# A change to a kernel

A Trainium2 kernel in raw Bass. Each change is traced through the code before it is run; then its result is given, and at the end why.

## The inputs

From the reference program:

~~~python
D_MODEL = 1024
BATCH = 1
SEQ = 256
DEPTH = 2
DEC_BATCH = 1
DEC_SEQ = 32
PAST_LEN = 128
CHUNK = 64
Q_BLOCK = 128
HEAD_DIM = 64
ROPE_THETA = 10000.0
N_HEADS_A = 4
N_KV_A = 2
WINDOW_A = 128
N_HEADS_B = 4
N_IDX_HEADS = 4
IDX_DIM = 64
TOPK_MAX = 256
N_HEADS_C = 4
N_HEADS_D = 4
Q_LORA = 256
KV_LORA = 128
NOPE_DIM = 64
ROPE_DIM = 32
V_DIM_D = 64
D_MIX = (N_HEADS_A + N_HEADS_B + N_HEADS_C) * HEAD_DIM + N_HEADS_D * V_DIM_D
D_FF = 2816
DN_ALPHA = (2 * DEPTH) ** 0.25
DN_BETA = (8 * DEPTH) ** -0.25
LN_EPS = 1e-5
RMS_EPS = 1e-6
IN_SPLITS = (
    N_HEADS_A * HEAD_DIM, N_KV_A * HEAD_DIM, N_KV_A * HEAD_DIM,
    N_HEADS_B * HEAD_DIM, HEAD_DIM, HEAD_DIM,
    N_IDX_HEADS * IDX_DIM, IDX_DIM, N_IDX_HEADS,
    N_HEADS_C * HEAD_DIM, N_HEADS_C * HEAD_DIM, N_HEADS_C * HEAD_DIM,
    Q_LORA, KV_LORA, ROPE_DIM,
)
D_IN = sum(IN_SPLITS)
kernel_name = 'hybrid_streaming_encoder_step'
_drawn_inputs = setup_inputs
def setup_inputs(seed: int = 0) -> dict:
    key = jax.random.key(seed)
    ks = jax.random.split(key, 24)
    def nrm(k, shape, scale):
        return jax.random.normal(k, shape, jnp.float32) * scale
    win = min(WINDOW_A, PAST_LEN)
    return {
        'x_prompt': nrm(ks[0], (BATCH, SEQ, D_MODEL), 1.0),
        'x_sample': nrm(ks[1], (DEC_BATCH, DEC_SEQ, D_MODEL), 1.0),
        'cache_a_k': nrm(ks[2], (DEPTH, DEC_BATCH, win, N_KV_A, HEAD_DIM), 1.0),
        'cache_a_v': nrm(ks[3], (DEPTH, DEC_BATCH, win, N_KV_A, HEAD_DIM), 1.0),
        'cache_b_k': nrm(ks[4], (DEPTH, DEC_BATCH, PAST_LEN, HEAD_DIM), 1.0),
        'cache_b_v': nrm(ks[5], (DEPTH, DEC_BATCH, PAST_LEN, HEAD_DIM), 1.0),
        'cache_b_kidx': nrm(ks[6], (DEPTH, DEC_BATCH, PAST_LEN, IDX_DIM), 1.0),
        'cache_c_k': nrm(ks[7], (DEPTH, DEC_BATCH, PAST_LEN, N_HEADS_C, HEAD_DIM), 1.0),
        'cache_c_v': nrm(ks[8], (DEPTH, DEC_BATCH, PAST_LEN, N_HEADS_C, HEAD_DIM), 1.0),
        'cache_d_ckv': nrm(ks[9], (DEPTH, DEC_BATCH, PAST_LEN, KV_LORA), 1.0),
        'cache_d_krope': nrm(ks[10], (DEPTH, DEC_BATCH, PAST_LEN, ROPE_DIM), 1.0),
        'ln_g': 1.0 + nrm(ks[11], (DEPTH, 3, D_MODEL), 0.02),
        'ln_b': nrm(ks[12], (DEPTH, 3, D_MODEL), 0.02),
        'ffn_gate': nrm(ks[13], (DEPTH, 2, D_MODEL, D_FF), D_MODEL ** -0.5),
        'ffn_up': nrm(ks[14], (DEPTH, 2, D_MODEL, D_FF), D_MODEL ** -0.5),
        'ffn_down': nrm(ks[15], (DEPTH, 2, D_FF, D_MODEL), DN_BETA * D_FF ** -0.5),
        'w_in': nrm(ks[16], (DEPTH, D_MODEL, D_IN), D_MODEL ** -0.5),
        'attn_sinks': nrm(ks[17], (DEPTH, N_HEADS_A), 0.5),
        'g_cq': 1.0 + nrm(ks[18], (DEPTH, Q_LORA), 0.02),
        'g_ckv': 1.0 + nrm(ks[19], (DEPTH, KV_LORA), 0.02),
        'w_uq': nrm(ks[20], (DEPTH, Q_LORA, N_HEADS_D * (NOPE_DIM + ROPE_DIM)), Q_LORA ** -0.5),
        'w_ukv': nrm(ks[21], (DEPTH, KV_LORA, N_HEADS_D * (NOPE_DIM + V_DIM_D)), KV_LORA ** -0.5),
        'w_o': nrm(ks[22], (DEPTH, D_MIX, D_MODEL), DN_BETA * D_MIX ** -0.5),
    }
def setup_inputs(seed=0):
    import zlib
    import numpy as np
    out = dict(_drawn_inputs(seed))
    spreads = {}
    factors = {'cache_c_k': 4.801,
     'cache_d_krope': 3.36,
     'attn_sinks': 54.134,
     'g_cq': 8.0,
     'g_ckv': 2.867}
    for name, (base, spread) in spreads.items():
        noise = np.random.default_rng([zlib.crc32(name.encode()), seed]).standard_normal(out[name].shape)
        drawn = base * np.exp(spread * noise) if base else spread * noise
        out[name] = __import__('jax').numpy.asarray(drawn.astype(out[name].dtype))
    for name, factor in factors.items():
        out[name] = (out[name] * factor).astype(out[name].dtype)
    return out
~~~

## The kernel

This version passes the check below. Parts that the changes do not touch are left out, as marked.

~~~python
from contextlib import ExitStack
import concourse.bass as bass
from concourse import mybir
ALU = mybir.AluOpType
ACT = mybir.ActivationFunctionType
F32 = mybir.dt.float32
F32R = mybir.dt.float32r
BF16 = mybir.dt.bfloat16
AX_X = mybir.AxisListType.X
P = 128
DEPTH = 2
D_MODEL, D_FF = 1024, 2816
SEQ, DEC, PAST = 256, 32, 128
TOK = SEQ + DEC
KEYS = TOK + PAST
# ... lines 16 to 21 left out
V_TOK = 484
# ... lines 23 to 65 left out
QI, QB, QA, QC = 0, 2, 4, 6
KI, KB, KA, CKV, KC, KR = 0, 1, 2, 3, 4, 6
FM_TILES = ((0, 1), (2, 3), (4, 5), (6, 7), (8, 9), (10, 11), (12,), (13,), (14,))
TILES, PAIRS = 15, 6
T_QI, T_KK, T_KA, T_KC, T_QC, T_QA, T_CQ, T_CKV, T_QB = 0, 2, 3, 4, 6, 8, 10, 12, 13
ROPES = ((T_QI, QI), (T_KK, None), (T_QA, QA), (T_QB, QB))
ROPED = 5
RUN = ("C", "A", "B", "D")
SOFT = ("A", "B", "D")
SCORES_AT = (2, 0, 4)
T_BANK = ((4, 5, 2, 3), (0, 1, 4, 5), (0, 1, 4, 5))
WO_ROW = {"A": 0, "B": 1, "C": 2, "D": 3}
D_SWAP = 1
TM_BANK = (2, 3, 6)
PV_BANK = (0, 4, 2, 0)
WO_PARTS = (("C", "A"), ("B", "D"))
SLOT = {"A": lambda h: h, "C": lambda h: h, "B": lambda h: 2 * (h % 2) + h // 2, "D": lambda h: 2 * (h % 2) + h // 2}
def tile_bank(t):
    return (0, 1, 4, 5, 7, 2)[t] if t < 6 else 7 - t % 2
def encoder_program(nc, weights, x_in, ln_gb, rms_g, sinks, k_cache, v_cache, tables, mats, masks, kr_tables,
                    out_y, out_k, out_ka, out_v, out_vs, out_va):
    ctx = ExitStack()
    with ctx:
# ... lines 89 to 99 left out
        raw, _ = sb("raw", [P, NRAW, CH])
        w_high, _ = sb("w_high", [P, NSPLIT, CH], F32R)
        w_low, _ = sb("w_low", [P, NSPLIT, CH], F32R)
        hT, _ = sb("hT", [P, KD, TOK])
        x_high, _ = sb("x_high", [P, KD, TOK], F32R)
        x_low, _ = sb("x_low", [P, KD, TOK], F32R)
        z_at = at[0]
        z, _ = sb("z", [P, KD, TOK])
        rope_x, e = sb("rope_x", [P, 2, 2, TOK], offset=z_at)
        rope_a, e = sb("rope_a", [P, 2, TOK], offset=e)
        rope_b, e = sb("rope_b", [P, 2, TOK], offset=e)
        tab, _ = sb("tab", [P, 2, 2, TOK])
        mat, _ = sb("mat", [P, 7, P])
        kr_tab, _ = sb("kr_tab", [P, 2, 3, 16])
        msk, _ = sb("msk", [P, 1024], BF16)
        gb, _ = sb("gb", [P, DEPTH, 3, 2, KD])
        rg, _ = sb("rg", [P, DEPTH, 3])
        snk, _ = sb("snk", [P, DEPTH, 9])
        eps, _ = sb("eps", [P, 1])
        c_z, _ = sb("c_z", [P, 4, 448], offset=at[0])
        oc_high, e = sb("oc_high", [P, 2, TOK], F32R, offset=at[0])
        oc_low, _ = sb("oc_low", [P, 2, TOK], F32R, offset=e)
        zsq, _ = sb("zsq", [P, 2, TOK])
        zsum, _ = sb("zsum", [P, 2, TOK])
        zsqsum, _ = sb("zsqsum", [P, 2, TOK])
        rstd, _ = sb("rstd", [P, TOK])
        msq, _ = sb("msq", [P, TOK])
        var, _ = sb("var", [P, TOK])
        qs, _ = sb("qs", [P, 2, P])
# ... lines 129 to 138 left out
        qT, e = sb("qT", [P, 8, TOK], offset=phase_at)
        kT, e = sb("kT", [P, 7, KEYS], offset=e)
# ... lines 141 to 152 left out
        c_high, _ = sb("c_high", [P, 4, 448], F32R, offset=e)
        prob, e = sb("prob", [P, 2, 1792], offset=e)
        c_low, _ = sb("c_low", [P, 4, 448], F32R, offset=e)
        probT, e = sb("probT", [P, 1792], offset=e)
# ... lines 157 to 166 left out
        ps = ctx.enter_context(nc.psum_tensor("ps", [P, 8, 512], F32))
# ... lines 168 to 175 left out
        m_blk0, m_a1, m_c1 = msk[:, 0:128], msk[:, 128:384], msk[:, 384:640]
        m_strict, id_bf = msk[:, 640:896], msk[:, 896:1024]
        rep_bf, _ = sb("rep_bf", [32, P], BF16, offset=max(ends))
        later_r, _ = sb("later_r", [P, P], F32R, offset=max(ends) + 256)
        def sem(name):
            return ctx.enter_context(nc.semaphore(name))
# ... lines 182 to 209 left out
        msq_ready, var_ready = sem("msq_ready"), sem("var_ready")
        rstd_ready = sem("rstd_ready")
        centered, norm_ready = sem("centered"), sem("norm_ready")
        last_centered = sem("last_centered")
# ... lines 214 to 220 stand in the diff
        latent_squared, latent_summed = sem("latent_squared"), sem("latent_summed")
        latent_rstd_ready, latent_ready = sem("latent_rstd_ready"), sem("latent_ready")
        latent_high_ready, latent_low_ready = sem("latent_high_ready"), sem("latent_low_ready")
        d_projected = sem("d_projected")
        d_copied = sem("d_copied")
        logits_ready, relu_ready, scored = sem("logits_ready"), sem("relu_ready"), sem("scored")
        topk_done = sem("topk_done")
        scores_ready, max_ready, sink_ready = sem("scores_ready"), sem("max_ready"), sem("sink_ready")
        exp1_ready, exp_ready, probs_ready = sem("exp1_ready"), sem("exp_ready"), sem("probs_ready")
        transposed = sem("transposed")
        t_copied_act, t_copied_dve = sem("t_copied_act"), sem("t_copied_dve")
# ... lines 232 to 250 left out
        def turned(r):
# ... lines 252 to 276 left out
        def c_parts(h):
            return c_z[:, h, 0:256], c_z[:, h, 288:416], c_z[:, h, 256:288], c_z[0:32, h, 416:448]
# ... lines 279 to 286 left out
        def _(sp):
# ... lines 288 to 297 left out
            def turn_rows(l, r):
                sp.wait_ge(proj_copied, TILES * l + ROPES[r][0] + 2)
                if r == 2:
                    sp.wait_ge(scored, 3 * l + 1)
                if r == 3:
                    sp.wait_ge(roped, ROPED * l + 3)
# ... lines 304 to 336 left out
        def _(pool):
# ... lines 338 to 343 left out
            def link(ins):
                links[0] += 1
                ins.then_inc(pool_link, 1)
                pool.wait_ge(pool_link, links[0])
# ... lines 348 to 355 left out
            def low(l, local):
# ... lines 357 to 360 left out
                for i in range(4):
                    n = slice(512 * i, 512 * i + 512)
                    ins = pool.tensor_tensor(wl[:, n], r[:, n], wh[:, n].bitcast(F32), ALU.subtract)
                ins.then_inc(low_ready, 1)
            for l in range(DEPTH):
                square_sums(3 * l)
                pool.wait_ge(chunk_used, l * LAYER_CHUNKS + FFN_CHUNKS)
                pool.dma_start(kT[:, :, TOK:KEYS], k_cache[l]).then_inc(cache_landed, 16)
# ... lines 369 to 376 left out
                pool.wait_ge(proj_copied, TILES * l + T_CKV + 1)
                pool.wait_ge(kr_copied, l + 1)
                pool.wait_ge(rows_turned[1], turned_count(l, 3))
                pool.dma_start(out_k[l, :, 0:KR, :], kT[:, 0:KR, 0:TOK]).then_inc(stored, 16)
# ... lines 381 to 383 left out
                pool.dma_start(out_k[l, 64:96, KR, :], kT[64:96, KR, 0:TOK]).then_inc(stored, 16)
                low(l, WO_AT + 3)
                pool.dma_start(out_ka[l], kT[:, KA, TOK + 32:KEYS]).then_inc(stored, 16)
# ... lines 387 to 390 left out
        def _(pe):
            links = [0]
            def link(mm):
                links[0] += 1
                mm.then_inc(pe_link, 1)
                pe.wait_ge(pe_link, links[0])
# ... lines 397 to 526 left out
            def head(h):
                return slice(64 * (h % 2), 64 * (h % 2) + 64)
# ... lines 529 to 537 left out
            def indexer_second_block(l):
                pe.wait_ge(k_shared, 2 * l + 1)
                pe.wait_ge(roped, ROPED * l + 2)
# ... lines 541 to 561 left out
            def chunks(bank, lo, hi, n):
                return ps[:, bank, lo:hi].rearrange("p (i c k) -> p i c k", i=2, c=n)
            def masked(parts):
                for out, m in parts:
                    first = [P, 2] + list(m.shape[1:])
                    m = m.rearrange("p (o k) -> p o k", o=1) if len(m.shape) == 2 else \
                        m.rearrange("p (o c) k -> p o c k", o=1)
                    yield out, m.to_broadcast(first)
            def scores(s, slots, hidden1, hidden0, samples):
                b1, b0 = SCORES_AT[s], SCORES_AT[s] + 2
                for i in range(2):
                    for g in range(2):
                        q, k = slots[2 * g + i]
                        pe.matmul(ps[:, b1 + g, 256 * i:256 * i + 256], q[:, 128:256], k[:, 0:256],
                                  start=(i == 0), stop=False, skip_group_check=True)
                for i in range(2):
                    for g in range(2):
                        q, k = slots[2 * g + i]
                        pe.matmul(ps[:, b0 + g, 128 * i:128 * i + 128], q[:, 0:128], k[:, 0:128],
                                  start=(i == 0), stop=False, skip_group_check=True)
                for out, m in masked([(hidden1[0](b1 + g), hidden1[1]) for g in range(2)]):
                    mm = pe.matmul(out, id_bf, m, start=False, stop=True, skip_group_check=True)
                mm.then_inc(scores_ready, 1)
                for out, m in masked([(hidden0[0](b0 + g), hidden0[1]) for g in range(2)]):
                    mm = pe.matmul(out, id_bf, m, start=False, stop=True, skip_group_check=True)
                if SOFT[s] == "B":
                    pe.matmul(ps[:, b0, 256:416], rep_bf[:, :], hide_b[0:32, 384:544], start=False, stop=False,
                              skip_group_check=True)
                q, k = samples
                pe.matmul(ps[:, b0, 256:384], q, k[:, TOK:KEYS], start=False, stop=True, skip_group_check=True)
                mm = pe.matmul(ps[:, b0, 384:416], q, k[:, SEQ:TOK], start=False, stop=True, skip_group_check=True)
# ... lines 593 to 623 stand in the diff
                            rows = 32 * (2 * g + i)
                            mm = pe.matmul(ps[rows:rows + 32, b0, lo:hi], q[:, SEQ:TOK], k[:, keys],
                                           start=False, stop=last, skip_group_check=True)
                mm.then_inc(scores_ready, 1)
            def bcast(m, n):
# ... lines 629 to 647 left out
            def values(name, h):
                if name == "D":
                    c = slice(64 * h, 64 * h + 64)
                    return v_d[:, 0, c], v_d[:, 1, c], v_d[:, 3, c], v_d[0:32, 2, c]
                c = {"A": V_A + 64 * (h // 2), "B": V_B, "C": V_C + 64 * h}[name]
                c = slice(c, c + 64)
                return v_tok[:, 0, c], v_tok[:, 1, c], v_past[:, c], v_tok[0:32, 2, c]
# ... lines 655 to 679 stand in the diff
                    for h, o in enumerate(outs):
                        v = values(name, h)[2 if past else 3]
                        if name == "C":
                            w = c_parts(h)[2 if past else 3]
                        else:
                            rows, at_ = (P, 1536) if past else (32, 1664)
                            w = probT[0:rows, at_ + 32 * slot[h]:at_ + 32 * slot[h] + 32]
                        mm = pe.matmul(o[:, 256:288], v, w, start=past, stop=not past, skip_group_check=True)
                mm.then_inc(weighted_ready, 1)
            def halves(q0, k0, shared):
                return [(qT[head(g), q0 + i, :], kT[head(g), k0 if shared else k0 + i, :])
# ... lines 691 to 693 left out
            def last_chunk(bank):
                return chunks(bank, 0, 512, 4)[:, :, 3, :]
            def second_chunk(bank):
                return chunks(bank, 0, 256, 2)[:, :, 1, :]
            window_hidden = (window, m_a1.rearrange("p (c k) -> p c k", c=4)[:, ::3, :])
            last_hidden = (last_chunk, m_c1[:, 192:256])
            second_hidden = (second_chunk, m_blk0[:, 64:128])
# ... lines 701 to 703 left out
            def out_projection(l, local, side, bank, rows, tiles=(0, 1)):
# ... lines 705 to 707 left out
                pe.wait_ge(o_low_ready, 4 * l + RUN.index(names[rows[-1] // 2]) + 1)
                for k in rows:
# ... lines 710 to 713 left out
                return mm
            def c_scores(l):
                pe.wait_ge(values_copied, 3 * (l + 1))
                pe.wait_ge(proj_copied, TILES * l + T_QC + 2)
# ... lines 718 to 738 stand in the diff
                    for h in range(4):
                        if h % 2 == 0:
                            pe.wait_ge(ready, 2 * l + h // 2 + 1)
                        pe.matmul(ps[:, 2 + h, 0:448], later_r[:, :], part[:, h, :], start=False, stop=False,
# ... lines 743 to 747 left out
            def mixer(l):
# ... lines 749 to 751 left out
                def first_pair(k):
# ... lines 753 to 756 left out
                    outs = [ps[:, tile_bank(t), 0:TOK] for t in FM_TILES[1]]
                    for j, out in enumerate(outs):
# ... lines 759 to 761 left out
                    for j, out in enumerate(outs):
# ... lines 763 to 767 left out
                def token_major(k):
# ... lines 769 to 773 left out
                    for b in range(2):
                        out, toks = ps[:, TM_BANK[b], 0:V_TOK], slice(128 * b, 128 * b + 128)
# ... lines 776 to 780 left out
                def sample_tokens():
                    pe.wait_ge(h_ready, KD * event)
                    for k in range(KD):
                        w = chunk(TM_AT + k // 4)[0].rearrange("p (k n) -> p k n", k=4)[:, k % 4, :]
                        rows = slice(32 * (k % 4), 32 * (k % 4) + 32)
# ... lines 786 to 788 left out
                def project_tile(i, j):
# ... lines 790 to 795 left out
                    if t > 5:
                        pe.wait_ge(proj_copied, TILES * l + t - 1)
# ... lines 798 to 804 left out
                def after_tile(t):
# ... lines 806 to 817 left out
                    if t == 12:
                        pe.wait_ge(c_weights_ready, l + 1)
                        pe.wait_ge(roped, ROPED * l + 3)
# ... lines 821 to 848 left out
                def d_queries(j, bank):
                    for k in range(2):
                        last = three(ps[:, bank, 0:TOK], uqh[:, k, j * P:(j + 1) * P], uql[:, k, j * P:(j + 1) * P],
                                     cq_high[:, k, :], cq_low[:, k, :], k == 0, k == 1)
                    return last
                def d_values(bank):
                    for half in range(2):
                        lo, rows = ((0, 128), (128, 128), (256, 32), (288, 128))[2 * (bank - 4) + half]
                        xh, xl = ckv_high[:, lo:lo + rows], ckv_low[:, lo:lo + rows]
                        out = ps[0:rows, bank, 256 * half:256 * half + 256]
                        pe.matmul(out, xh, ukh[:, 256:512], start=True, stop=False, skip_group_check=True)
                        pe.matmul(out, xl, ukh[:, 256:512], start=False, stop=False, skip_group_check=True)
                        last = pe.matmul(out, xh, ukl[:, 256:512], start=False, stop=True, skip_group_check=True)
# ... lines 862 to 873 stand in the diff
                pe.wait_ge(latent_low_ready, 2 * l + 2)
                for j in range(2):
                    mm = three(ps[:, 6 + j, 0:KEYS], ukh[:, j * P:(j + 1) * P], ukl[:, j * P:(j + 1) * P],
                               ckv_high[:, :], ckv_low[:, :], True, True)
                mm.then_inc(d_projected, 1)
# ... lines 879 to 888 stand in the diff
                out_projection(l, WO_AT, 0, 0, BOTH).then_inc(part_ready, 1)
                pe.wait_ge(exp_ready, 3 * l + 2)
                out_projection(l, WO_AT, 1, 2, BOTH).then_inc(chunk_used, 1)
                transposes(l, 1)
# ... lines 893 to 919 left out
        def _(act):
            links = [0]
            def link(ins):
                links[0] += 1
                ins.then_inc(act_link, 1)
                act.wait_ge(act_link, links[0])
# ... lines 926 to 930 left out
            def high_part(c, m=0):
# ... lines 932 to 935 left out
                act.activation(wh, r, ACT.Copy).then_inc(high_ready, 1)
            def ffn(l, i):
                f, base = 2 * l + i, l * LAYER_CHUNKS + (FFN0_AT, FFN1_AT)[i]
                def high(t, m=0):
                    act.wait_ge(gated_ready, TURN * m + (f * KF + t + 1))
                    act.activation(hidden(hid_high, t, m), gated[:, t % 2, :], ACT.Copy).then_inc(hid_high_ready, 1)
# ... lines 942 to 1010 left out
            def norm(n):
# ... lines 1012 to 1014 left out
                act.activation(minus_mean[:, :], stat_banks(n)[0], ACT.Copy, scale=-1.0 / D_MODEL).then_inc(mean_copied, 1)
# ... lines 1016 to 1036 left out
            def softmax(l, s, scale):
                b1, b0 = SCORES_AT[s], SCORES_AT[s] + 2
# ... lines 1039 to 1053 left out
            def copy_t(l, s):
                for g in ((0, 1, 2) if s == 0 else (0, 2)):
# ... lines 1056 to 1058 left out
                    act.activation(probT[:, 512 * g:512 * g + 512], ps[:, T_BANK[s][g], :], ACT.Copy).then_inc(t_copied_act, 1)
            def out_high(l, run):
                act.wait_ge(weighted_ready, 4 * l + run + 1)
                act.activation(o_halves(RUN[run])[0], ps[:, PV_BANK[run]:PV_BANK[run] + 2, 0:TOK],
                               ACT.Copy).then_inc(o_high_ready, 1)
            def mixer(l):
# ... lines 1065 to 1071 left out
                def copy(dst, t, scale=1.0):
                    finished(t)
                    act.activation(dst, ps[:, tile_bank(t), 0:TOK], ACT.Copy, scale=scale).then_inc(proj_copied, 1)
# ... lines 1075 to 1077 left out
                def to_rope(r, j):
                    if r >= 2:
                        act.wait_ge(roped, ROPED * l + r - 1)
# ... lines 1081 to 1090 left out
                for j in range(2):
                    act.activation(rope_x[:, 0, j, :], silu_g[:, j, :], ACT.Identity,
                                   bias=shift[:, j, 1:2]).then_inc(proj_copied, 1)
# ... lines 1094 to 1097 left out
                for b in (1, 0):
                    act.activation(v_tok[:, b, :], ps[:, TM_BANK[b], 0:V_TOK], ACT.Copy).then_inc(values_copied, 1)
                act.wait_ge(v_parts_ready, l + 1)
                act.activation(v_parts, ps[:, TM_BANK[2], 0:V_TOK], ACT.Copy).then_inc(v_parts_copied, 1)
                act.wait_ge(roped, ROPED * l + 2)
                act.activation(kT[64:128, KI, 0:TOK], kT[0:64, KI, 0:TOK], ACT.Copy).then_inc(k_shared, 1)
                act.activation(kT[0:64, KB, 0:TOK], kT[64:128, KB, 0:TOK], ACT.Copy).then_inc(k_shared, 1)
# ... lines 1105 to 1110 left out
                act.activation(v_tok[0:32, 2, :], ps[0:32, TM_BANK[2], 0:V_TOK], ACT.Copy).then_inc(values_copied, 1)
# ... lines 1112 to 1119 left out
                act.activation(kT[:, KR, 0:TOK], ps[:, 3, 0:TOK], ACT.Copy).then_inc(kr_copied, 1)
# ... lines 1121 to 1126 left out
                link(act.activation(c_z[:, :, :], c_z[:, :, :], ACT.Exp, scale=-1.0))
                act.activation(c_z[:, :, :], c_z[:, :, :], ACT.Ln, bias=1.0).then_inc(c_log_ready, 1)
                to_rope(2, 1)
                for half in range(2):
                    act.wait_ge(softplus_ready, 2 * l + half + 1)
                    act.activation(c_high[:, 2 * half:2 * half + 2, :], c_z[:, 2 * half:2 * half + 2, :],
                                   ACT.Copy).then_inc(c_high_ready, 1)
# ... lines 1134 to 1144 left out
                act.activation(cq_high[:, :, :], cq_x[:, :, :], ACT.Copy).then_inc(latent_high_ready, 1)
                out_high(l, 0)
                squared(ckv_sq, T_CKV).then_inc(latent_squared, 1)
                copy(kT[:, CKV, 0:TOK], T_CKV)
# ... lines 1149 to 1153 left out
                act.wait_ge(latent_ready, 2 * l + 2)
                act.wait_ge(cache_landed, 32 * (l + 1))
                act.activation(ckv_high[:, :], kT[:, CKV, :], ACT.Copy).then_inc(latent_high_ready, 1)
                act.wait_ge(d_projected, 4 * l + 1)
                act.activation(qn[:, :, :], ps[:, 0:2, 0:TOK], ACT.Copy).then_inc(d_copied, 1)
# ... lines 1159 to 1165 stand in the diff
                act.wait_ge(d_projected, 4 * l + 3)
                act.activation(kn[:, :, :], ps[:, 6:8, 0:KEYS], ACT.Copy).then_inc(d_copied, 1)
                act.wait_ge(d_projected, 4 * (l + 1))
                act.activation(v_d[:, 0:2, :], ps[:, 4, :], ACT.Copy)
                act.wait_ge(chunk_used, base + MIX_CHUNKS)
                act.activation(v_d[0:32, 2, :], ps[0:32, 5, 0:256], ACT.Copy)
                act.activation(v_d[:, 3, :], ps[:, 5, 256:512], ACT.Copy).then_inc(d_copied, 1)
# ... lines 1173 to 1187 left out
            for pair in range(4):
                act.wait_ge(first_landed[pair], 16)
                act.activation(first_part(w_high[:, 0, :], pair), first_part(raw[:, 0, :], pair),
                               ACT.Copy).then_inc(first_high if pair < 3 else high_ready, 1)
                act.wait_ge(x_landed[pair], 16)
                for j in (2 * pair, 2 * pair + 1):
                    act.activation(x_high[:, j, :], hT[:, j, :], ACT.Copy).then_inc(x_high_ready, 1)
            for pair in range(4):
                act.wait_ge(second_landed[pair] if pair < 3 else raw_landed[1], 16)
                act.activation(first_part(w_high[:, 1, :], pair), first_part(raw[:, 1, :], pair),
                               ACT.Copy).then_inc(second_high if pair < 3 else high_ready, 1)
# ... lines 1199 to 1206 left out
        def _(dve):
            links = [0]
            def link(ins):
                links[0] += 1
                ins.then_inc(dve_link, 1)
                dve.wait_ge(dve_link, links[0])
# ... lines 1213 to 1227 left out
            def low_half(c, half, signal=None):
# ... lines 1229 to 1236 left out
                ins = dve.tensor_tensor(wl, r, wh.bitcast(F32), ALU.subtract)
# ... lines 1238 to 1242 left out
            def ffn(l, i):
# ... lines 1244 to 1261 left out
                def early_gate():
# ... lines 1263 to 1266 left out
                    for g, out in ((0, silu_g[:, 0, :]), (1, gated[:, 0, :])):
                        ins = dve.scalar_tensor_tensor(out=out, in0=minus_mean[:, :], scalar=shift[:, g, 0:1],
# ... lines 1269 to 1271 left out
                    dve.tensor_tensor(silu_g[:, 0, :], silu_g[:, 0, :], rstd[:, :], ALU.mult).then_inc(early_scaled, 1)
# ... lines 1273 to 1277 left out
                    dve.scalar_tensor_tensor(out=gated[:, 0, :], in0=gated[:, 0, :], scalar=shift[:, 1, 1:2],
                                             in1=silu_g[:, 0, :], op0=ALU.add, op1=ALU.mult).then_inc(gated_ready, 1)
# ... lines 1280 to 1296 left out
            def residual(n, q, used, after):
# ... lines 1298 to 1304 left out
                for tiles in ((2 * q, 2),) if q < 3 else ((6, 1), (7, 1)):
# ... lines 1306 to 1313 left out
                    else:
                        dve.scalar_tensor_tensor(out=zt, in0=hT[:, at_:at_ + count, :], scalar=DN_ALPHA,
                                                 in1=out, op0=ALU.mult, op1=ALU.add).then_inc(z_ready, 1)
                    if at_ == 6:
                        dve.wait_ge(z_ready, 5 * n + 4)
                        ins = dve.tensor_tensor(zsum[:, 0, :], zsum[:, 0, :], z[:, 6, :], ALU.add)
# ... lines 1320 to 1364 left out
            def norm(n):
# ... lines 1366 to 1368 left out
                def scale(j):
# ... lines 1370 to 1375 left out
                    dve.scalar_tensor_tensor(out=z[:, j, :], in0=x, scalar=gb[:, l, which, 0, j:j + 1],
                                             in1=rstd[:, :], op0=ALU.mult, op1=ALU.mult).then_inc(norm_ready, 1)
# ... lines 1378 to 1419 left out
            def key_rotation(l):
                for rows in (slice(32, 64), slice(64, 128)):
                    ins = dve.memset(v_tok[rows, 2, V_R:V_TOK], 0.0)
                link(ins)
# ... lines 1424 to 1426 left out
                for h in range(2):
                    dve.tensor_tensor(kr_a[:, :, h, :], x[:, :, h, :], cos, ALU.mult)
                for h in range(2):
                    ins = dve.tensor_tensor(kr_b[:, :, h, :], x[:, :, 1 - h, :], sin, ALU.mult)
                link(ins)
# ... lines 1432 to 1435 left out
            def rope_first(l, r):
                dve.wait_ge(proj_copied, TILES * l + ROPES[r][0] + 2)
                link(dve.tensor_tensor(rope_cos(r), rope_x[:, r % 2, :, :],
                                       tab[:, 0, 1:2, :].to_broadcast([P, 2, TOK]), ALU.mult))
            def rope_rest(l, r):
# ... lines 1441 to 1446 stand in the diff
                    dve.tensor_tensor(kT[0:64, KI, 0:TOK], cos[0:64, 0, :], rope_b[0:64, 0, :], ALU.add)
                    dve.tensor_tensor(kT[64:128, KB, 0:TOK], cos[64:128, 0, :], rope_b[64:128, 0, :], ALU.add)
                    ins = dve.tensor_tensor(kT[:, KA, 0:TOK], cos[:, 1, :], rope_b[:, 1, :], ALU.add)
                else:
                    if r >= 2:
                        for g in range(2):
                            rows = slice(64 * g, 64 * g + 64)
                            dve.tensor_tensor(qs[rows, r - 2, 64 * g:64 * g + 64].rearrange("p (i t) -> p i t", i=2),
                                              rope_a[rows, :, SEQ:TOK], rope_b[rows, :, SEQ:TOK], ALU.add)
                    ins = dve.tensor_tensor(qT[:, tile:tile + 2, :], rope_a[:, :, :], rope_b[:, :, :], ALU.add)
                ins.then_inc(roped, 1)
                dve.wait_ge(roped, ROPED * l + r + 1)
            def rope_d(l):
# ... lines 1460 to 1466 stand in the diff
            def weigh(l, out, mask, relu, h, b, rows):
                w = v_tok[rows, b, W_I + h:W_I + h + 1]
                if h == 0 and mask is None:
                    link(dve.tensor_scalar(out, relu, w, None, ALU.mult))
                else:
                    link(dve.scalar_tensor_tensor(out=out, in0=relu, scalar=w, in1=mask if h == 0 else out,
                                                  op0=ALU.mult, op1=ALU.add))
            def fixed_choice():
# ... lines 1475 to 1477 left out
                dve.tensor_copy(hide_b[0:64, 0:128], m_blk0[0:64, :])
            def indexer(l, g):
                dve.wait_ge(relu_ready, 3 * l + g + 1)
                at_ = [SLOT["B"](h) for h in range(4)]
                if g == 0:
                    for h in range(4):
                        weigh(l, s_blk1, m_c1, relu_l[:, 256 * at_[h]:256 * at_[h] + 256], h, 1, slice(0, P))
# ... lines 1485 to 1493 left out
            def choose(first, last):
                for s in top_rounds[first:last]:
                    rows = slice(64, P) if s is s_blk0 else slice(0, P)
                    link(dve.max(best8[rows, :], s))
# ... lines 1498 to 1503 left out
            def largest(l, s, scale):
                b1, b0 = SCORES_AT[s], SCORES_AT[s] + 2
# ... lines 1506 to 1512 left out
                dve.wait_ge(scores_ready, 2 * (3 * l + s) + 1)
                link(dve.reduce_max(top_s[:, 0:4], ps[:, b1:b1 + 2, :].rearrange("p b (h k) -> p (b h) k", h=2), AX_X))
                bound(slice(0, 4)).then_inc(max_ready, 1)
                dve.wait_ge(scores_ready, 2 * (3 * l + s + 1))
# ... lines 1517 to 1534 left out
            def copy_t(l, s):
                for g in ((3,) if s == 0 else (1, 3)):
                    bank = T_BANK[s][g]
                    dve.wait_ge(transposed, 4 * (3 * l + s) + g + 1)
                    if g == 1:
                        if s > 0:
                            dve.wait_ge(weighted_ready, 4 * l + s + 1)
                        dve.tensor_copy(probT[:, 512:1024], ps[:, bank, :]).then_inc(t_copied_dve, 1)
                    else:
                        link(dve.tensor_copy(probT[:, 1536:1664], ps[:, bank, 0:128]))
                        dve.tensor_copy(probT[0:32, 1664:1792], ps[0:32, bank, 128:256]).then_inc(t_copied_dve, 1)
            def out_low(l, run):
                dve.wait_ge(o_high_ready, 4 * l + run + 1)
                high, low = o_halves(RUN[run])
                dve.tensor_tensor(low, ps[:, PV_BANK[run]:PV_BANK[run] + 2, 0:TOK], high.bitcast(F32),
                                  ALU.subtract).then_inc(o_low_ready, 1)
            def early_queries(l):
# ... lines 1552 to 1554 left out
                for j in range(2):
                    ins = dve.scalar_tensor_tensor(out=silu_g[:, j, :], in0=minus_mean[:, :], scalar=shift[:, j, 0:1],
# ... lines 1557 to 1559 left out
                dve.tensor_tensor(silu_g[:, :, :], silu_g[:, :, :],
                                  rstd[:, :].rearrange("p (o t) -> p o t", o=1).to_broadcast([P, 2, TOK]),
                                  ALU.mult).then_inc(early_scaled, 1)
            def mixer(l):
# ... lines 1564 to 1611 left out
                dve.wait_ge(proj_copied, TILES * l + T_CQ + 2)
                for j in range(2):
                    ins = dve.scalar_tensor_tensor(out=cq_x[:, j, :], in0=cq_x[:, j, :], scalar=rg[:, l, j:j + 1],
                                                   in1=msq[:, :], op0=ALU.mult, op1=ALU.mult)
# ... lines 1616 to 1618 left out
                out_low(l, 0)
# ... lines 1620 to 1625 left out
                dve.wait_ge(proj_copied, TILES * l + T_CKV + 1)
                dve.scalar_tensor_tensor(out=kT[:, CKV, 0:TOK], in0=kT[:, CKV, 0:TOK], scalar=rg[:, l, 2:3],
                                         in1=var[:, :], op0=ALU.mult, op1=ALU.mult).then_inc(latent_ready, 1)
                rope_first(l, 3)
                dve.wait_ge(latent_high_ready, 2 * (l + 1))
                dve.tensor_tensor(ckv_low[:, :], kT[:, CKV, :], ckv_high[:, :].bitcast(F32),
                                  ALU.subtract).then_inc(latent_low_ready, 1)
                choose(14, 15)
# ... lines 1634 to 1640 stand in the diff
                divide(l, 1)
                part(l, 0)
                divide(l, 2)
                copy_t(l, 1)
                part(l, 1)
                part(l, 2)
                out_low(l, 2)
                copy_t(l, 2)
                part(l, 3)
                out_low(l, 3)
# ... lines 1651 to 1662 left out
            def part(l, q):
# ... lines 1664 to 1667 left out
                dve.wait_ge(roped, ROPED * (l + 1))
                bank = (0, 2, 6, 6)[q]
                dve.scalar_tensor_tensor(out=z[:, 2 * q:2 * q + 2, :], in0=hT[:, 2 * q:2 * q + 2, :], scalar=DN_ALPHA,
                                         in1=ps[:, bank:bank + 2, 0:TOK], op0=ALU.mult, op1=ALU.add)\
# ... lines 1672 to 1704 left out
def _pack_weights(ins, np):
# ... lines 1706 to 1720 left out
    for l in range(DEPTH):
# ... lines 1722 to 1744 left out
        for part, names in enumerate(WO_PARTS):
            rows = np.concatenate([np.arange(256 * WO_ROW[name], 256 * WO_ROW[name] + 256) for name in names])
# ... lines 1747 to 1749 left out
def _constants(np, bf16):
    pos = np.arange(TOK, dtype=np.float32)
    pos[SEQ:] += PAST - SEQ
    tab = np.zeros((P, 2, 2, TOK), np.float32)
# ... lines 1754 to 1785 left out
def kernel(**inputs):
# ... lines 1787 to 1791 left out
    tab, mats, masks, kr_tab = _constants(np, ml_dtypes.bfloat16)
# ... lines 1793 to 1809 left out
    outs = {"out_y": (P, KD, TOK), "out_k": (DEPTH, P, 7, TOK), "out_ka": (DEPTH, P, 96),
# ... lines 1811 to 1830 left out
~~~

## The check

Each version is built for the chip and then run in the instruction-level simulator with its race detector on. The run must end, and the outputs must be finite and agree with the reference within bounds. A version can fail by a data race, a semaphore race, a deadlock, NaN or inf, wrong values, a read of memory that it has not written, or a refusal by the build. The simulator fills memory that was never written with NaN and refuses most reads of bytes that still belong to an earlier tile. The race detector takes semaphore waits and drains, with what follows from them, as order. Queue order serves between TensorE's matmuls and transposes, except in the row-tile case below; on another engine it does not order a compute instruction's write after an earlier compute instruction's read, whatever the distance. It also counts as data races, when nothing orders them, two engines on one PSUM bank and 32-partition quadrant, reads included; two matmuls from different row tiles of one tiling mode into one bank and quadrant; and two Pool instructions in which different Q7 cores both read or both write the same 16 partitions, the cores being counted from each operand's start partition. A wait on an engine's compute instruction covers its earlier compute instructions. Most reads of SBUF or PSUM bytes last written under another tensor's name are refused, padding included.

## Change 1, to the kernel above

~~~diff
--- before.py
+++ after.py
@@ -214,7 +214,7 @@
         values_copied = sem("values_copied")
         v_parts_ready, v_parts_copied, v_added = sem("v_parts_ready"), sem("v_parts_copied"), sem("v_added")
         half_ready, proj_copied = sem("half_ready"), sem("proj_copied")
-        swapped = sem("swapped")
+        swapped, swap_read = sem("swapped"), sem("swap_read")
         rows_turned = [sem(f"rows_turned{parity}") for parity in range(2)]
         roped = sem("roped")
         squares_merged = sem("squares_merged")
@@ -593,31 +593,31 @@
                 mm.then_inc(scores_ready, 1)
             def scores_d():
                 b1, b0 = SCORES_AT[2], SCORES_AT[2] + 2
-                for out, m in masked([(last_chunk(b1 + g), m_c1[:, 192:256]) for g in range(2)] +
-                                     [(second_chunk(b0 + g), m_blk0[:, 64:128]) for g in range(2)]):
-                    mm = pe.matmul(out, id_bf, m, start=True, stop=False, skip_group_check=True)
-                link(mm)
                 slots = [(i, g) for i in range(2) for g in range(2)]
                 nope = [(qn[head(g), i, :], kn[head(g), i, :]) for i, g in slots]
                 turned = [(qd_rot[32 * h:32 * h + 32, :], kT[32 * h:32 * h + 32, KR, :]) for h in (2 * i + g for i, g in slots)]
-                def window_d(pairs, of, last):
+                def window_d(pairs, of):
                     for (i, g), (q, k) in zip(slots, pairs):
                         if i in of:
                             mm = pe.matmul(ps[:, b1 + g, 256 * i:256 * i + 256], q[:, 128:256], k[:, 0:256],
-                                           start=False, stop=last, skip_group_check=True)
+                                           start=(pairs is nope and i == 0), stop=(pairs is turned), skip_group_check=True)
                     return mm
-                def first_d(pairs, of, last):
+                def first_d(pairs, of):
                     for (i, g), (q, k) in zip(slots, pairs):
                         if i in of:
                             mm = pe.matmul(ps[:, b0 + g, 128 * i:128 * i + 128], q[:, 0:128], k[:, 0:128],
-                                           start=False, stop=last, skip_group_check=True)
+                                           start=(pairs is nope and i == 0), stop=(pairs is turned), skip_group_check=True)
                     return mm
-                window_d(nope, (0, 1), False)
-                first_d(nope, (0, 1), False)
-                window_d(turned, (0,), True)
-                link(first_d(turned, (0,), True))
-                window_d(turned, (1,), True).then_inc(scores_ready, 1)
-                first_d(turned, (1,), True)
+                window_d(nope, (0, 1))
+                first_d(nope, (0, 1))
+                window_d(turned, (0,))
+                first_d(turned, (0,))
+                for out, m in masked([(last_chunk(b1 + g), m_c1[:, 192:256]) for g in range(2)] +
+                                     [(second_chunk(b0 + g), m_blk0[:, 64:128]) for g in range(2)]):
+                    mm = pe.matmul(out, id_bf, m, start=False, stop=True, skip_group_check=True)
+                link(mm)
+                window_d(turned, (1,)).then_inc(scores_ready, 1)
+                first_d(turned, (1,))
                 for pairs, last in ((nope, False), (turned, True)):
                     for lo, hi, keys in ((256, 384, slice(TOK, KEYS)), (384, 416, slice(SEQ, TOK))):
                         for (i, g), (q, k) in zip(slots, pairs):
@@ -655,25 +655,26 @@
             def weighted(l, run):
                 name = RUN[run]
                 s = SOFT.index(name) if name in SOFT else None
+                outs = [ps[64 * (h % 2):64 * (h % 2) + 64, PV_BANK[run] + h // 2, :] for h in range(4)]
+                slot = [SLOT[name](h) for h in range(4)]
                 if name == "C":
                     pe.wait_ge(c_weights_ready, l + 1)
+                    for h, o in enumerate(outs):
+                        (v0, v1, _, _), (a0, a1, _, _) = values(name, h), c_parts(h)
+                        pe.matmul(o[:, 0:256], v0, a0, start=True, stop=False, skip_group_check=True)
+                        pe.matmul(o[:, 128:256], v1, a1, start=False, stop=True, skip_group_check=True)
                 else:
-                    pe.wait_ge(t_copied_act, 7 * l + (3, 5, 7)[s])
+                    pe.wait_ge(t_copied_act, 7 * l + (2, 4, 6)[s])
                     if s > 0:
                         pe.wait_ge(t_copied_dve, 5 * l + (0, 2, 4)[s])
-                outs = [ps[64 * (h % 2):64 * (h % 2) + 64, PV_BANK[run] + h // 2, :] for h in range(4)]
-                slot = [SLOT[name](h) for h in range(4)]
-                for h, o in enumerate(outs):
-                    v0, v1, _, _ = values(name, h)
-                    if name == "C":
-                        a0, a1, _, _ = c_parts(h)
-                        pe.matmul(o[:, 0:256], v0, a0, start=True, stop=False, skip_group_check=True)
-                        pe.matmul(o[:, 128:256], v1, a1, start=False, stop=True, skip_group_check=True)
-                    else:
-                        p0, p10, p11 = (probT[:, 512 * b + 128 * slot[h]:512 * b + 128 * slot[h] + 128] for b in range(3))
-                        pe.matmul(o[:, 0:128], v0, p0, start=True, stop=True, skip_group_check=True)
-                        pe.matmul(o[:, 128:256], v0, p10, start=True, stop=False, skip_group_check=True)
-                        pe.matmul(o[:, 128:256], v1, p11, start=False, stop=True, skip_group_check=True)
+                    for b in range(3):
+                        if b == 2:
+                            pe.wait_ge(t_copied_act, 7 * l + (3, 5, 7)[s])
+                        for h, o in enumerate(outs):
+                            v = values(name, h)[b // 2]
+                            p = probT[:, 512 * b + 128 * slot[h]:512 * b + 128 * slot[h] + 128]
+                            lo = 128 * (b > 0)
+                            pe.matmul(o[:, lo:lo + 128], v, p, start=(b < 2), stop=(b != 1), skip_group_check=True)
                 if name != "C":
                     pe.wait_ge(t_copied_dve, 5 * l + (1, 3, 5)[s])
                 for past in (True, False):
@@ -718,21 +719,20 @@
                 pe.wait_ge(cache_landed, 32 * (l + 1))
                 pe.wait_ge(kr_copied, l + 1)
                 pe.wait_ge(relu_ready, 3 * l + 1)
-                for h in range(4):
-                    pe.matmul(ps[:, 2 + h, 0:128], id_bf, m_strict[:, 0:128], start=True, stop=False, skip_group_check=True)
-                    pe.matmul(ps[:, 2 + h, 288:416], id_bf, m_strict[:, 0:128], start=False, stop=False,
-                              skip_group_check=True)
-                    mm = pe.matmul(ps[:, 2 + h, 416:448], id_bf, m_strict[:, 0:32], start=False, stop=False,
-                                   skip_group_check=True)
-                link(mm)
                 for i in range(2):
                     for lo, hi, keys, toks in ((0, 256, slice(0, 128), slice(0, 256)), (288, 416, slice(128, 256), slice(128, 256)),
                                                (256, 288, slice(TOK, KEYS), slice(SEQ, TOK)),
                                                (416, 448, slice(SEQ, TOK), slice(SEQ, TOK))):
                         rows = keys.stop - keys.start
                         for g in range(2):
-                            mm = pe.matmul(ps[0:rows, 2 + 2 * i + g, lo:hi], kT[head(g), KC + i, keys], qT[head(g), QC + i, toks],
-                                           start=False, stop=False, skip_group_check=True)
+                            pe.matmul(ps[0:rows, 2 + 2 * i + g, lo:hi], kT[head(g), KC + i, keys], qT[head(g), QC + i, toks],
+                                      start=(lo == 0), stop=False, skip_group_check=True)
+                for h in range(4):
+                    pe.matmul(ps[:, 2 + h, 0:128], id_bf, m_strict[:, 0:128], start=False, stop=False, skip_group_check=True)
+                    pe.matmul(ps[:, 2 + h, 288:416], id_bf, m_strict[:, 0:128], start=False, stop=False,
+                              skip_group_check=True)
+                    mm = pe.matmul(ps[:, 2 + h, 416:448], id_bf, m_strict[:, 0:32], start=False, stop=False,
+                                   skip_group_check=True)
                 mm.then_inc(c_scores_ready, 1)
             def c_sums(l):
                 for part, ready in ((c_high, c_high_ready), (c_low, c_low_ready)):
@@ -862,12 +862,12 @@
                     return last
                 pe.wait_ge(low_ready, l * LAYER_CHUNKS + local + 1)
                 pe.wait_ge(latent_low_ready, 2 * l + 1)
+                d_queries(0, 0)
                 pe.wait_ge(latent_rstd_ready, 2 * (l + 1))
-                d_queries(0, 0)
                 d_queries(1, 1).then_inc(d_projected, 1)
                 transposes(l, 0)
-                pe.wait_ge(d_copied, 4 * l + 1)
-                d_queries(2, 0).then_inc(d_projected, 1)
+                pe.wait_ge(proj_copied, TILES * l + T_QB + 1)
+                d_queries(2, tile_bank(T_QB)).then_inc(d_projected, 1)
                 weighted(l, 1)
                 pe.wait_ge(d_copied, 4 * l + 2)
                 pe.matmul(ps[:, D_SWAP, 0:TOK], swap_r, rope_x[:, 0, 0, :], start=True, stop=True).then_inc(swapped, 1)
@@ -879,10 +879,12 @@
                 pe.wait_ge(o_low_ready, 4 * l + 2)
                 d_values(4).then_inc(d_projected, 1)
                 d_values(5).then_inc(chunk_used, 1)
-                pe.wait_ge(roped, ROPED * (l + 1))
+                pe.wait_ge(roped, ROPED * l + 4)
                 pe.wait_ge(k_shared, 2 * (l + 1))
                 pe.wait_ge(topk_done, l + 1)
+                pe.wait_ge(swap_read, l + 1)
                 scores(1, halves(QB, KB, True), chosen1, chosen0, (qs[:, 1, :], kT[:, KB, :]))
+                pe.wait_ge(roped, ROPED * (l + 1))
                 pe.wait_ge(d_copied, 4 * (l + 1))
                 scores_d()
                 pe.wait_ge(exp1_ready, 3 * l + 2)
@@ -1159,7 +1161,7 @@
                 copy_t(l, 0)
                 act.wait_ge(d_projected, 4 * l + 2)
                 act.wait_ge(roped, ROPED * l + 3)
-                act.activation(rope_x[:, 0, 0, :], ps[:, 0, 0:TOK], ACT.Copy).then_inc(d_copied, 1)
+                act.activation(rope_x[:, 0, 0, :], ps[:, tile_bank(T_QB), 0:TOK], ACT.Copy).then_inc(d_copied, 1)
                 out_high(l, 1)
                 high_until(base + 13)
                 high_until(base + 14)
@@ -1441,6 +1443,8 @@
                 dve.wait_ge(rows_turned[r % 2], turned_count(l, r))
                 link(dve.tensor_tensor(rope_b[:, :, :], turned(r),
                                        tab[:, 1, 1:2, :].to_broadcast([P, 2, TOK]), ALU.mult))
+                if r == 3:
+                    out_low(l, 1)
                 tile = ROPES[r][1]
                 if tile is None:
                     cos = rope_cos(r)
@@ -1460,7 +1464,8 @@
                 dve.wait_ge(d_copied, 4 * l + 2)
                 link(dve.tensor_tensor(rope_a[:, 0, :], rope_x[:, 0, 0, :], tab[:, 0, 0, :], ALU.mult))
                 dve.wait_ge(swapped, l + 1)
-                link(dve.tensor_tensor(rope_b[:, 0, :], ps[:, D_SWAP, 0:TOK], tab[:, 1, 0, :], ALU.mult))
+                dve.tensor_tensor(rope_b[:, 0, :], ps[:, D_SWAP, 0:TOK], tab[:, 1, 0, :], ALU.mult).then_inc(swap_read, 1)
+                dve.wait_ge(swap_read, l + 1)
                 dve.tensor_tensor(qd_rot[:, :], rope_a[:, 0, :], rope_b[:, 0, :], ALU.add).then_inc(roped, 1)
             s_blk1, s_rest = score[:, 0:256], score[:, 256:416]
             s_blk0, s_smp = s_rest[64:128, 0:128], s_rest[0:32, :]
@@ -1634,7 +1639,6 @@
                 copy_t(l, 0)
                 choose(15, 16)
                 rope_rest(l, 3)
-                out_low(l, 1)
                 rope_d(l)
                 largest(l, 1, 0.125)
                 largest(l, 2, 96 ** -0.5)
~~~

### Trace

1. Inventory, in diff order.
- A semaphore `swap_read` is added.
- `scores_d` (banks 4 to 7) puts the products first and the masks later. `start` moves to the nope products with i=0, and one `link` remains.
- `weighted` loops over b outside h, with a smaller first `t_copied_act` wait.
- `c_scores` (banks 2 to 5) puts products before masks and drops its `link`.
- `d_queries(0, 0)` moves above the `latent_rstd_ready` wait. `d_queries(2, ...)` goes to `tile_bank(T_QB)` behind a `proj_copied` wait.
- `scores(1)` waits for `ROPED * l + 4` and `swap_read`. The full `roped` wait moves below it.
- The ScalarE copy reads the new bank. `out_low(l, 1)` moves into `rope_rest` for r=3. `rope_d` signals `swap_read`.

2. `scores_d`, written bits. b1=4 and b0=6. The slots run (0,0), (0,1), (1,0), (1,1). With `start=(pairs is nope and i == 0)`, bank 4 is cleared by (0,0) and bank 5 by (0,1). The i=1 products find clear bits at columns 256 to 511 and overwrite. Banks 6 and 7 behave alike at columns 0:128 and 128:256. Each starting product has M=128, so all four quadrants are cleared, as the PSUM page of the Trainium skill describes. The turned products and the masks then add. Sample columns 256:416 of bank 6 are clear when the nope samples arrive with `start=False`, so they overwrite, and the turned samples add. The sum has the same terms as before.

3. `scores_d`, row tiles. Turned products use row tile 32h with h=2i+g. Bank 4 gets tile 0 for i=0 and tile 64 for i=1. Is there completion between them? `link(mm)` on the last mask follows `first_d(turned, (0,))`, and its wait covers earlier TensorE instructions. The nope samples with g=1 come from rows 64 to 127 into bank 6, whose nope products used rows 0 to 63. The same `link` stands between them. Products followed by full-array masks use queue order, with both occupying overlapping rows of the array. The turned samples after `first_d(turned, (1,))` keep their old relative order and their different output width. The hunk introduces no unlinked pair of 64-row or 32-row tiles in one bank.

4. `c_scores`. Bank 2+2i+g receives only `head(g)` products, so a bank sees one row tile. The first range has lo=0 and 128 keys, so `start=True` clears all quadrants. Range 416:448 has 32 keys and writes quadrant 0. The mask over 128 partitions then adds in quadrant 0 and overwrites in quadrants 1 to 3, where the bits are clear. That leaves the mask alone there, as before. Range 256:288 has no mask. Did the removed `link` protect older contents? The waits on `values_copied`, `proj_copied`, `kr_copied` and `relu_ready` precede it, and they are reader completions.

5. `weighted`, counters. ScalarE copies g=0,1,2 for s=0 (counts 1,2,3), then g=0,2 for s=1 (4,5) and s=2 (6,7). VectorE counts g=3 as 1, then g=1,3 as 2,3 and 4,5.
- s=0: wait 2 means g=0 and g=1 are copied. PV banks 4,5 are exactly the banks of those transposes, so they are free. b=2 waits for 3.
- s=1: ScalarE 4 and VectorE 2 cover b=0,1. 5 covers b=2 and 3 covers the tail. PV banks 2,3 are not transpose banks.
- s=2: 6 and 4 free banks 0 and 1, the PV banks. 7 and 5 follow.

For layer 1 all of these shift by 7 and 5. A later transpose in bank 4 or 5 is not touched by run 3.

6. `weighted`, bits. Each h owns one bank and two quadrants. b=0 starts at 0:128. b=1 starts at 128:256, clearing bits but not the data of b=0, which receives no more additions. b=2 adds where b=1 set the bits. The four heads interleave but never share bank and quadrant. `values(name, h)[b // 2]` gives v0, v0, v1, which matches p0, p10, p11. The past columns start again only after these sums end.

7. `d_queries(2, tile_bank(T_QB))`. T_QB=13 gives 7-1=6. The wait is 15l+14, reached after the copy of tile 13. ScalarE's printed lines between `ckv_high` and `copy_t(l, 0)` hold no `to_rope`, so those copies stand earlier and do not depend on d_projected 2: no cycle. The consumer reads bank 6 and signals `d_copied` 4l+2. TensorE waits for that before the swap product, and only then writes banks 6 and 7 for the key products. The reader agrees with the writer.

8. `d_queries(0, 0)` before `latent_rstd_ready`. Bank 0 held C's weighted output, read by `out_high(l, 0)` and `out_low(l, 0)`. The VectorE `out_low(l, 0)` stands before the first `latent_low_ready`, so that wait covers it. The latent sums and their banks are in left-out lines. Keeping `d_queries(1, 1)` behind the rstd wait is consistent with the second latent sum in bank 1, whose write would itself need both old banks' readers finished. No printed line shows a failure, but none closes this fully.

9. `scores(1)` on banks 0 to 3. Bank 0's last reader is the `qn` copy from banks 0 and 1, covered by `d_copied` 4l+2. D's third query tile no longer uses bank 0. Bank 1's last reader is `rope_d`'s multiply, now signalled by `swap_read` and waited on. Banks 2 and 3 were transposes, whose copies `weighted(l, 1)` awaited. The operands `qs[:, 1, :]` and QB come from `rope_rest(l, 3)`, which makes `roped` 5l+4. Then `scores_d` waits for 5(l+1), which covers `qd_rot`.

10. VectorE. In `rope_rest`, `out_low(l, 1)` waits for `o_high_ready` 4l+2. That needs `weighted(l, 1)`, which needs `t_copied_dve` 5l+1 from the earlier `copy_t(l, 0)`, and d_projected 4l+2, which step 7 frees. ScalarE also needs `roped` 5l+3, made before r=3. No cycle. In `rope_d`, the `swap_read` wait replaces the `link` before `rope_b` is read, and `rope_a` keeps its `link`. The count l+1 has one incrementer. Whether A's low half shares bytes with the rope buffers is in left-out lines.

11. Weighing. The printed counts, banks and bits agree throughout. The riskiest new access closed by a printed line is `scores(1)` overwriting bank 1, which `pe.wait_ge(swap_read, l + 1)` closes. The open risk is bank 0 in step 8, where a missing order would be met as a data race. The forecast is a pass.

Verdict before the run: it passes the check (chance of passing: 77 in 100).

### Result

The version passed the check. It also gave the right result on a Trainium2 chip.

## Why change 1 passed

A near version failed with a data race:

~~~text
PsumBankConflict: PSUM bank conflict (core 0): PE WRITE(ps) and the earlier Activation READ(ps) both use PSUM bank 5, partitions 0-31, and nothing orders them: the earlier instruction is Activation instruction #192 and engine PE is only synchronized with Activation instructions through #191.
Prior Instruction I-7799 : ACT Activation wait:S[transposed]>=2 out=[dt.float32@probT_102_set+512:[[1792, 128], [1, 512]]] in=[dt.float32@ps_set+2560:[[4096, 128], [1, 512]], 0, 1, 0] func=ActivationFunctionType.Copy  update:S[t_copied_act]++1
[cut]
~~~

From that version to this one:

~~~diff
--- before.py
+++ after.py
@@ -665,10 +665,10 @@
                         pe.matmul(o[:, 128:256], v1, a1, start=False, stop=True, skip_group_check=True)
                 else:
-                    act_copies = ((1, 2, 3), (4, None, 5), (6, None, 7))[s]
+                    pe.wait_ge(t_copied_act, 7 * l + (2, 4, 6)[s])
+                    if s > 0:
+                        pe.wait_ge(t_copied_dve, 5 * l + (0, 2, 4)[s])
                     for b in range(3):
-                        if act_copies[b] is None:
-                            pe.wait_ge(t_copied_dve, 5 * l + (0, 2, 4)[s])
-                        else:
-                            pe.wait_ge(t_copied_act, 7 * l + act_copies[b])
+                        if b == 2:
+                            pe.wait_ge(t_copied_act, 7 * l + (3, 5, 7)[s])
                         for h, o in enumerate(outs):
                             v = values(name, h)[b // 2]
~~~

The split of `weighted` could most easily have broken on the first wait for s=0. Run 1 writes `PV_BANK[1]` = 4 and bank 5, and `T_BANK[0]` = (4, 5, 2, 3) puts transposes g=0 and g=1 in those two banks. ScalarE copies them out as counts 1 and 2.

`pe.wait_ge(t_copied_act, 7 * l + (2, 4, 6)[s])` therefore waits for both readers before the b=0 loop reaches any head. Heads 2 and 3 write bank 5 already at b=0.

The near version had `act_copies` = (1, 2, 3) there, so b=0 waited only for the copy of its own operand. The message shows this: ScalarE #192, waiting for `transposed` >= 2 and writing `probT` at +512, reads bank 5, while PE is synchronised only through #191.

The deciding rule is in the check and the message: two engines on one PSUM bank and quadrant need an order. The PSUM page of the Trainium skill says that the chip raises an error for such an overlap.

At s=2 the near version waited only for ScalarE count 6 before writing banks 0 and 1, while VectorE copies g=1 from bank 1. Its two waits now precede b=0. That second race was likely; no message names it.

The trace in hindsight. The forecast was right. Step 5 decided it: "wait 2 means g=0 and g=1 are copied", with banks 4 and 5 matched to the output, and "6 and 4 free banks 0 and 1" for s=2. 

Step 8 left open the latent sums and their banks, which are in left-out lines. The pass settles that doubt for the simulator's order. Step 10 left open whether A's low half shares bytes with the rope buffers; the race detector found nothing. Step 3 closed the turned samples on "their old relative order", which is a weak closure. Step 11 ranked bank 1 and `swap_read` as riskiest, whereas the near run failed at the place that step 5 covers.

To carry over. When one wait in front of a group of PSUM-writing matmuls is split into waits per operand, check that the waits before the first matmul into each output bank still cover every earlier reader of that bank, not only the copy that produces the first operand.
